# A change to a kernel

A Trainium2 kernel in Tile. Each change is traced through the code before it is run; then its result is given, and at the end why.

## The inputs

From the reference program:

~~~python
D_MODEL = 1024
BATCH = 1
SEQ = 2048
DEPTH = 2
HEAD_DIM = 64
N_Q_HEADS = 8
N_KV_HEADS = 2
Q_PER_KV = N_Q_HEADS // N_KV_HEADS
ATTN_WIDTH = N_Q_HEADS * HEAD_DIM
KV_WIDTH = N_KV_HEADS * HEAD_DIM
WINDOW = 128
ATTN_BLOCK = 128
ROPE_DIM = HEAD_DIM // 4
ROPE_THETA = 500000.0
N_SG_GROUPS = 8
SG_GROUP_DIM = 64
SG_WIDTH = N_SG_GROUPS * SG_GROUP_DIM
SG_CHUNK = 128
EVEN_GATE_WIDTH = ATTN_WIDTH + SG_WIDTH
EVEN_SPLITS = tuple(int(s) for s in np.cumsum([ATTN_WIDTH, KV_WIDTH, KV_WIDTH, SG_WIDTH, SG_WIDTH]))
EVEN_IN_WIDTH = EVEN_SPLITS[-1] + EVEN_GATE_WIDTH
RNN_WIDTH = D_MODEL
RNN_HEADS = 8
RNN_HEAD_DIM = RNN_WIDTH // RNN_HEADS
CONV_WIDTH = 4
CONV_PAD = (2, 1)
RG_LRU_C = 8.0
ODD_IN_WIDTH = 2 * RNN_WIDTH
N_EVEN = (DEPTH + 1) // 2
N_ODD = DEPTH // 2
DEEPNORM_ALPHA = (2 * DEPTH) ** 0.25
DEEPNORM_BETA = (8 * DEPTH) ** -0.25
LN_EPS = 1e-5
NEG_INF = -1e30
kernel_name = "hybrid_swa_gmlp_rglru_deepnorm_encoder"
_first_inputs = setup_inputs
~~~

The reference program's inputs, by name, type and shape:

~~~text
x: float32 [1, 2048, 1024]
c: float32 [1, 1024]
positions: int32 [1, 2048]
ada_w: float32 [2, 1024, 3072]
ada_b: float32 [2, 3072]
ln_g: float32 [2, 1024]
ln_b: float32 [2, 1024]
ev_w_in: float32 [1, 1024, 2816]
ev_w_out: float32 [1, 1024, 1024]
ev_sink: float32 [1, 8]
ev_sg_ln_g: float32 [1, 512]
ev_sg_ln_b: float32 [1, 512]
ev_sg_w: float32 [1, 8, 128, 128]
ev_sg_b: float32 [1, 8, 128]
od_w_in: float32 [1, 1024, 2048]
od_conv_w: float32 [1, 4, 1024]
od_conv_b: float32 [1, 1024]
od_w_a: float32 [1, 2, 8, 128, 128]
od_b_a: float32 [1, 2, 1024]
od_w_x: float32 [1, 2, 8, 128, 128]
od_b_x: float32 [1, 2, 1024]
od_lam: float32 [1, 2, 1024]
od_w_out: float32 [1, 1024, 1024]
~~~

## The kernel

This version passes the check below. Parts that the changes do not touch are left out, as marked.

~~~python
from contextlib import ExitStack
import concourse.bass as bass
import concourse.tile as tile
from concourse import mybir
from concourse._compat import with_exitstack
F32 = mybir.dt.float32
F32R = mybir.dt.float32r
I32 = mybir.dt.int32
AF = mybir.ActivationFunctionType
ALU = mybir.AluOpType
AX = mybir.AxisListType
PSUM = bass.MemoryType.PSUM
DRAM = bass.MemoryType.DRAM
S = 2048
D = 1024
KD = D // 128
C = 512
NT = S // C
ALPHA = 4.0 ** 0.25
EPS = 1e-5
BIG = 8e30
INV_FREQ = (1.0, 0.1939227432012558, 0.03760603070259094, 0.007292664609849453, 0.0014142135623842478,
            0.00027424818836152554, 5.3182957344688475e-05, 1.0313385246263351e-05)
PI = 3.14159265358979323846
PI_CLAMP = 3.1415925
BATCH = 2
NEL = 6
def two_pi_pieces(scale):
    from fractions import Fraction
    two_pi = Fraction("6.283185307179586476925286766559005768394338798750211641949889") * scale
    e = 0
    while Fraction(2) ** e <= two_pi:
        e += 1
    pieces = []
    rest = two_pi
    for _ in range(5):
        e -= 12
        n = int(rest / Fraction(2) ** e)
        pieces.append(float(n * Fraction(2) ** e))
        rest -= n * Fraction(2) ** e
    return pieces
@with_exitstack
def kernel_body(
    ctx: ExitStack,
    tc: tile.TileContext,
    x: bass.AP,
    c: bass.AP,
# ... lines 48 to 63 left out
    od_b_a: bass.AP,
    od_w_x: bass.AP,
    od_b_x: bass.AP,
    od_lam: bass.AP,
    od_w_out: bass.AP,
    out: bass.AP,
):
    nc = tc.nc
    act = nc.scalar.activation
    tt = nc.vector.tensor_tensor
    ts = nc.vector.tensor_scalar
    stt = nc.vector.scalar_tensor_tensor
    load = nc.sync.dma_start
    store = nc.sync.dma_start
    xs = x[0]
    left = nc.default_side
    right = "right" if left == "left" else "left"
    def pool(stack, name, side=None, bufs=1, space=None):
        kw = {} if space is None else {"space": space}
        if side is not None:
            kw["side"] = side
        return stack.enter_context(tc.tile_pool(name=name, bufs=bufs, reuse_waits="tile", **kw))
    const = pool(ctx, "const")
    dram = ctx.enter_context(tc.tile_pool(name="scratch", bufs=1, space=DRAM))
    h_d = []
    o_d = []
    for t in range(NT):
        h_d.append([])
        for i in range(2):
            hd = dram.tile([128, KD, C], F32, name=f"h_d{t}_{i}")
            h_d[t].append(hd)
        od = dram.tile([128, 4, C], F32, name=f"o_d{t}")
        o_d.append(od)
    x1_d = dram.tile([S, D], F32, name="x1_d")
    y_d = dram.tile([128, KD, S], F32, name="y_d")
    b_d = dram.tile([128, KD, S], F32, name="b_d")
    wo_d = []
    for i in range(16):
        wd = dram.tile([128, 2, C], F32, name=f"wo_d{i}")
        wo_d.append(wd)
    w_d = []
    for i in range(40):
        wd = dram.tile([128, 2, C], F32, name=f"w_d{i}")
        w_d.append(wd)
    ident = const.tile([128, 128], F32, name="ident")
    ident_r = const.tile([128, 128], F32R, name="ident_r")
    ones = const.tile([128, 128], F32, name="ones")
    nhalf = const.tile([128, 8], F32, name="nhalf")
    cond = const.tile([128, KD], F32, name="cond")
    vcol0 = const.tile([128, 56], F32, name="vcol0")
    vcol1 = const.tile([128, 88], F32, name="vcol1")
    shift = const.tile([128, 2, KD], F32, name="shift")
    scale = const.tile([128, 2, KD], F32, name="scale")
    psp = const.tile([128, 16], F32, name="psp")
    nsp = const.tile([128, 16], F32, name="nsp")
    hbx = const.tile([128, 16], F32, name="hbx")
    carry_f = const.tile([128, KD], F32, name="carry_f")
    halo_x = const.tile([128, KD, 4], F32, name="halo_x")
    halo_g = const.tile([128, KD, 2], F32, name="halo_g")
    first_h = const.tile([128, NT, KD], F32, name="first_h")
    first_a = const.tile([128, NT, KD], F32, name="first_a")
    def rsqrt_eps(dst, src, mul):
        n = dst.shape[-1]
        nc.gpsimd.tensor_scalar(out=dst, in0=src, scalar1=mul, scalar2=EPS, op0=ALU.mult, op1=ALU.add)
        nc.gpsimd.tensor_tensor(out=dst, in0=dst, in1=nhalf[:, 0:n], op=ALU.pow)
    def split(hi, lo, src):
        act(out=hi, in_=src, func=AF.Copy)
        tt(out=lo, in0=src, in1=hi.bitcast(F32), op=ALU.subtract)
    def mm3(ps, ahi, alo, bhi, blo, first, last):
        nc.tensor.matmul(ps, lhsT=ahi, rhs=bhi, start=first, stop=False)
        nc.tensor.matmul(ps, lhsT=ahi, rhs=blo, start=False, stop=False)
        nc.tensor.matmul(ps, lhsT=alo, rhs=bhi, start=False, stop=last)
    def bank(p, tag, shape=(128, C)):
        t = p.tile(list(shape), F32, tag=tag, name=tag)
        return t
    def modulation(mp, pp, tag, layer, part, n, gate=None):
        c0 = part * D + n * C
        acc = mp.tile([128, C], F32, tag="macc", bufs=2, name="macc")
        for k2 in range(KD // 2):
            aw = mp.tile([128, 2, C], F32, tag=tag, name="aw")
# ... lines 144 to 150 left out
        ps = bank(*pp)
        if part == 2:
            brow = mp.tile([1, C], F32, tag="brow", bufs=1, name="brow")
# ... lines 154 to 167 left out
    sa = ctx.enter_context(ExitStack())
    sb = ExitStack()
    ap = pool(sb, "attn", right)
    pj = pool(sb, "apj", bufs=2, space=PSUM)
# ... lines 172 to 177 left out
    posi = ap.tile([16, 128], I32, name="posi")
    load(out=posi, in_=positions.rearrange("o (b p) -> (o b) p", p=128))
    crow = ap.tile([8, 128], F32, name="crow")
# ... lines 181 to 185 left out
    vrow0 = ap.tile([56, 128], F32, name="vrow0")
# ... lines 187 to 189 left out
    nsink = ap.tile([128, 8], F32, name="nsink")
    nc.gpsimd.dma_start(out=nsink, in_=ev_sink.broadcast_to([128, 8]))
    ps = bank(px, "px")
    nc.tensor.transpose(ps[:, 0:8], crow, ident[0:8, 0:8])
    act(out=cond, in_=ps[:, 0:8], func=AF.Silu)
    class Ring:
        def __init__(self, p, tag, bufs):
            self.p, self.t, self.b = p, tag, bufs
        def tile(self, shape, dt, tag=None, bufs=None, name=None):
            if tag == "aw":
                tag, bufs = self.t, self.b
            r = self.p.tile(shape, dt, tag=tag, bufs=bufs, name=name)
            return r
    def modulation_rows(n):
        c0 = D + n * C
        ps = bank(pj, "pj")
        for k2 in range(KD // 2):
            aw = ap.tile([128, 2, C], F32, tag="P", bufs=4, name="awr")
# ... lines 208 to 211 left out
        row = ap.tile([1, C], F32, tag="qs", bufs=1, name="mrow")
        act(out=row, in_=ps[0:1, :], func=AF.Copy)
        ps = bank(psc, "psc")
# ... lines 215 to 218 left out
        stt(out=scale[:, 0, 4 * n:4 * n + 4], in0=ps[:, 0:4], scalar=1.0, in1=vcol0[:, v0:v0 + 4], op0=ALU.add,
            op1=ALU.add)
    cos_t = ap.tile([128, 16, 8], F32, name="cos_t")
    sin_t = ap.tile([128, 16, 8], F32, name="sin_t")
    mask = ap.tile([128, 384], F32, name="mask")
    posf = ap.tile([16, 128], F32, name="posf")
    nc.vector.tensor_copy(posf, posi)
    ps = bank(px, "px")
    nc.tensor.transpose(ps[:, 0:16], posf, ident[0:16, 0:16])
    ang = ap.tile([128, 16, 8], F32, name="ang")
    for i in range(8):
        ts(out=ang[:, :, i], in0=ps[:, 0:16], scalar1=INV_FREQ[i], scalar2=None, op0=ALU.mult)
    angl = ap.tile([128, 16, 8], F32, name="angl")
    turn = ap.tile([128, 16, 8], F32, name="turn")
    tmp = ap.tile([128, 16, 8], F32, name="tmp")
# ... lines 234 to 236 left out
        ts(out=turn, in0=ang, scalar1=1.0 / (2.0 * PI * lev), scalar2=magic, op0=ALU.mult, op1=ALU.add)
        ts(out=turn, in0=turn, scalar1=-magic, scalar2=None, op0=ALU.add)
# ... lines 239 to 241 left out
    tt(out=ang, in0=ang, in1=angl, op=ALU.add)
    ts(out=turn, in0=ang, scalar1=PI, scalar2=-2.0 * PI, op0=ALU.is_gt, op1=ALU.mult)
    ts(out=tmp, in0=ang, scalar1=-PI, scalar2=2.0 * PI, op0=ALU.is_lt, op1=ALU.mult)
    tt(out=ang, in0=ang, in1=turn, op=ALU.add)
    tt(out=ang, in0=ang, in1=tmp, op=ALU.add)
    ts(out=ang, in0=ang, scalar1=PI_CLAMP, scalar2=-PI_CLAMP, op0=ALU.min, op1=ALU.max)
    act(out=sin_t, in_=ang, func=AF.Sin)
    stt(out=turn, in0=ang, scalar=-1.0, in1=ang, op0=ALU.mult, op1=ALU.max)
    ts(out=turn, in0=turn, scalar1=-1.0, scalar2=PI / 2.0, op0=ALU.mult, op1=ALU.add)
    act(out=cos_t, in_=turn, func=AF.Sin)
    ps = bank(px, "px")
# ... lines 253 to 258 left out
    wqh = jp.tile([128, KD, 768], F32R, name="wqh")
    wql = jp.tile([128, KD, 768], F32R, name="wql")
    for k in range(KD):
        raw = jp.tile([128, 768], F32, tag="raw", bufs=2, name="raw")
        load(out=raw, in_=ev_w_in[0, k * 128:k * 128 + 128, 0:768])
        split(wqh[:, k], wql[:, k], raw)
    ts(out=nsink, in0=nsink, scalar1=-1.0, scalar2=None, op0=ALU.mult)
# ... lines 266 to 270 left out
    kT = ap.tile([128, 3, S], F32R, name="kT")
    vt = ap.tile([128, S // 128, 128], F32, name="vt")
    NB = S // 128
# ... lines 274 to 276 left out
    def build(u):
        t, uu = divmod(u, 2)
        hT = ([], [])
        for k2 in range(4):
            xp = jp.tile([128, 2, 256], F32, tag="xp", bufs=2, name="xp")
            load(out=xp, in_=xs[u * 256:u * 256 + 256, k2 * 256:k2 * 256 + 256].rearrange("(b p) f -> p b f", p=128))
            hi = jp.tile([128, 2, 256], F32R, tag="act", bufs=18, name="hhi")
            lo = jp.tile([128, 2, 256], F32R, tag="act", bufs=18, name="hlo")
# ... lines 285 to 288 left out
            h = jp.tile([128, 2, 256], F32, tag="hm", bufs=2, name="hm")
# ... lines 290 to 300 left out
    def project(blk):
        if blk >= NB:
            return
        hT = hTs[blk // 2]
        sl = slice(blk % 2 * 128, blk % 2 * 128 + 128)
# ... lines 306 to 312 left out
        qk = ap.tile([128, 10, 64], F32, tag="qk", bufs=4, name="qk")
# ... lines 314 to 317 left out
        rot = ap.tile([128, 4, 10, 8], F32, tag="rot", bufs=2, name="rot")
# ... lines 319 to 331 left out
        ks = ap.tile([128, 3, 128], F32R, tag="ks", bufs=2, name="ks")
# ... lines 333 to 335 left out
        tt(out=ks[:, 2, :].rearrange("p (k d) -> p k d", k=2), in0=kf, in1=kd[:, :, 0, :].bitcast(F32),
           op=ALU.subtract)
        ps = bank(px, "px")
# ... lines 339 to 342 left out
    def window(blk):
        lo_b = max(blk - 1, 0)
        return lo_b, min(blk + 2, NB) - lo_b
    def scores(blk):
# ... lines 347 to 349 left out
        W = nb * 128
# ... lines 351 to 353 left out
        qs = ap.tile([128, 8, 128], F32R, tag="qs", bufs=1, name="qs")
        qt = ap.tile([128, 8, 128], F32R, tag="qT", bufs=2, name="qT")
        nm = ap.tile([128, 8], F32, tag="nm", bufs=2, name="nm")
        rs = ap.tile([128, 8], F32, tag="rs", bufs=2, name="rs")
        es = ap.tile([128, 8], F32, tag="es", bufs=2, name="es")
        P = []
# ... lines 360 to 367 left out
        for kv in range(2):
            hs = slice(4 * kv, 4 * kv + 4)
            p = ap.tile([128, 4, 384], F32, tag="P", bufs=4, name="P")
# ... lines 371 to 391 left out
    def values(blk):
        lo_b, nb = window(blk)
        P = Pb.pop(blk)
        ops = bank(po, "po")
        for j in range(nb):
# ... lines 397 to 400 left out
            pt = ap.tile([128, 2, C], F32, tag="PT", bufs=2, name="PT")
            if j % 2 == 0:
                act(out=pt, in_=ps, func=AF.Copy)
            else:
                nc.vector.tensor_copy(pt, ps)
            for kv in range(2):
                nc.tensor.matmul(ops[64 * kv:64 * kv + 64, :], lhsT=vt[:, lo_b + j, 64 * kv:64 * kv + 64],
                                 rhs=pt[:, kv], start=(j == 0), stop=(j == nb - 1))
        t, b = divmod(blk, 4)
        o = ap.tile([128, 4, 128], F32, tag="oq", bufs=2, name="oq")
        act(out=o, in_=ops.rearrange("p (g n) -> p g n", g=4), func=AF.Copy)
        store(out=o_d[t][:, :, b * 128:b * 128 + 128], in_=o)
    build(0)
    project(0)
# ... lines 415 to 418 left out
    for blk in range(NB):
        scores(blk + 1)
        values(blk)
        project(blk + 3)
        if blk % 2 == 0 and blk + 4 < NB:
            build((blk + 4) // 2)
        if blk + 3 == NB - 1:
            spj.close()
    sb.close()
    cp = pool(sa, "work", left)
    pj = pool(sa, "pj", bufs=4, space=PSUM)
    pm = pool(sa, "pm", bufs=4, space=PSUM)
    def act_pair():
        hi = cp.tile([128, 2, C], F32R, tag="act", bufs=13, name="ahi")
        lo = cp.tile([128, 2, C], F32R, tag="act", bufs=13, name="alo")
        return hi, lo
    def wunit(srcs, perm=False):
        raw = cp.tile([128, C], F32, tag="raw", bufs=3, name="raw")
        for dst, src in srcs(raw):
            load(out=dst, in_=src)
        hl = cp.tile([128, 2, C], F32R, tag="hl", bufs=8, name="hl")
        if perm:
            v = [hl[:, i].rearrange("p (i u d) -> p i u d", u=2, i=4) for i in range(2)]
            split(v[0], v[1], raw.rearrange("p (u i d) -> p i u d", u=2, i=4))
        else:
            split(hl[:, 0], hl[:, 1], raw)
        return hl
    def banks():
        return [bank(pj, "pj") for _ in range(4)]
    def job_cm(unit, hT):
        ps = banks()
        for k in range(KD):
            hl = unit(k)
            for i in range(4):
                sl = slice(i * 128, i * 128 + 128)
                mm3(ps[i], hl[:, 0, sl], hl[:, 1, sl], hT[0][k], hT[1][k], k == 0, k == KD - 1)
        return ps
    def job_tm(unit, hT):
        ps = banks()
        for k in range(KD):
            hl = unit(k)
            for b in range(4):
                sl = slice(b * 128, b * 128 + 128)
                mm3(ps[b], hT[0][k][:, sl], hT[1][k][:, sl], hl[:, 0], hl[:, 1], k == 0, k == KD - 1)
        return ps
    def norm_rows(p, z, dst, g_bc, b_bc):
        st6 = p.tile([128, 2, 6], F32, tag="st6", bufs=2, name="st6")
        for n in range(2):
            nc.vector.bn_stats(st6[:, n, :], z[:, n * C:n * C + C])
        mv = p.tile([128, 2], F32, tag="mv", bufs=2, name="mv")
        nc.vector.bn_aggr(mv, st6.rearrange("p a b -> p (a b)"))
        rstd = p.tile([128, 1], F32, tag="rstd", bufs=2, name="rstd")
        rsqrt_eps(rstd, mv[:, 1:2], 1.0)
        stt(out=z, in0=z, scalar=mv[:, 0:1], in1=g_bc, op0=ALU.subtract, op1=ALU.mult)
        stt(out=z, in0=z, scalar=rstd, in1=b_bc, op0=ALU.mult, op1=ALU.add)
        store(out=dst, in_=z)
    sd = ExitStack()
    bp = pool(sd, "sgate", right)
    g_bc = bp.tile([128, D], F32, name="g_bc")
    b_bc = bp.tile([128, D], F32, name="b_bc")
    gate0 = bp.tile([128, D], F32, name="gate0")
    gate1 = bp.tile([128, D], F32, name="gate1")
    gates = (gate0, gate1)
    load(out=g_bc, in_=ln_g[0:1, :].broadcast_to([128, D]))
    load(out=b_bc, in_=ln_b[0:1, :].broadcast_to([128, D]))
    wsT = bp.tile([128, 8, 128], F32, name="wsT")
    bias_sg = bp.tile([128, 4, 128], F32, name="bias_sg")
    for g in range(2):
        wr = bp.tile([128, 4, 128], F32, tag="wsr", bufs=1, name="wsr")
        load(out=wr, in_=ev_sg_w[0, 4 * g:4 * g + 4].rearrange("g p q -> p g q"))
        ps = bank(pm, "pm")
        for i in range(4):
            nc.tensor.transpose(ps[:, i * 128:i * 128 + 128], wr[:, i, :], ident)
        act(out=wsT[:, 4 * g:4 * g + 4, :], in_=ps.rearrange("p (g n) -> p g n", g=4), func=AF.Copy)
    bs = ev_sg_b.rearrange("o (i u) p -> u o i p", u=2)
    for u in range(2):
        load(out=bias_sg[64 * u:64 * u + 64], in_=bs[u].broadcast_to([64, 4, 128]))
    ps = bank(pm, "pm")
    for u in range(2):
        nc.tensor.matmul(ps[64 * u:64 * u + 64, :], lhsT=ones[:, 0:64],
                         rhs=wsT.rearrange("p (i u) n -> p u i n", u=2)[:, u], start=True, stop=True)
    for i in range(4):
        stt(out=bias_sg[:, i, :], in0=ps[:, i * 128:i * 128 + 128], scalar=vcol0[:, 52 + i:53 + i],
            in1=bias_sg[:, i, :], op0=ALU.mult, op1=ALU.add)
    def cols(w, c0):
        return lambda k: (lambda raw: [(raw, w[k * 128:k * 128 + 128, c0:c0 + C])])
    def out_rows(w, c0):
        def f(k):
            if k < 4:
                return lambda raw: [(raw[64 * u:64 * u + 64], w[256 * u + 64 * k:256 * u + 64 * k + 64, c0:c0 + C])
                                    for u in range(2)]
            return lambda raw: [(raw, w[k * 128:k * 128 + 128, c0:c0 + C])]
        return f
    w0 = ev_w_in[0]
    w1 = ev_w_out[0]
    def load_hT(t):
        hT = ([], [])
        for k2 in range(4):
            hi, lo = act_pair()
            nc.gpsimd.dma_start(out=hi, in_=h_d[t][0][:, 2 * k2:2 * k2 + 2, :])
            nc.gpsimd.dma_start(out=lo, in_=h_d[t][1][:, 2 * k2:2 * k2 + 2, :])
            for j in range(2):
                hT[0].append(hi[:, j])
                hT[1].append(lo[:, j])
        return hT
    def put_y(y, slot, yt, yp):
        split(yp[0][:, slot % 2], yp[1][:, slot % 2], yt)
        y[0][slot] = yp[0][:, slot % 2]
        y[1][slot] = yp[1][:, slot % 2]
    def sgate(t, hT):
        cs = cols(w0, 1280)
        ps = job_tm(lambda k: wunit(cs(k)), hT)
        sv = []
        for b in range(4):
            pv = ps[b].rearrange("p (g d) -> p g d", g=8)
            mu = bp.tile([128, 8], F32, tag="mu", bufs=2, name="mu")
            nc.vector.tensor_reduce(out=mu, in_=pv, axis=AX.X, op=ALU.add)
            ts(out=mu, in0=mu, scalar1=-1.0 / 64.0, scalar2=None, op0=ALU.mult)
            v = bp.tile([128, 8, 64], F32, tag="sv", bufs=5, name="sv")
            sv.append(v)
            tt(out=v, in0=pv, in1=mu[:, :, None].to_broadcast([128, 8, 64]), op=ALU.add)
            sq = bp.tile([128, 8, 64], F32, tag="sq", bufs=2, name="sq")
            act(out=sq, in_=v, func=AF.Square)
            var = bp.tile([128, 8], F32, tag="var", bufs=2, name="var")
            nc.vector.tensor_reduce(out=var, in_=sq, axis=AX.X, op=ALU.add)
            rsqrt_eps(var, var, 1.0 / 64.0)
            tt(out=v, in0=v, in1=var[:, :, None].to_broadcast([128, 8, 64]), op=ALU.mult)
        gu = bp.tile([128, 4, C], F32, tag="gu", bufs=1, name="gu")
        cg = cols(w0, 2304)
        ps = job_cm(lambda k: wunit(cg(k)), hT)
        for i in range(4):
            act(out=gu[:, i], in_=ps[i], func=AF.Silu)
        cu = cols(w0, 768)
        ps = job_cm(lambda k: wunit(cu(k)), hT)
        for i in range(4):
            tt(out=gu[:, i], in0=ps[i], in1=gu[:, i], op=ALU.mult)
        y = ([None] * 8, [None] * 8)
        for i in range(4):
            ps = bank(pm, "pm")
            for b in range(4):
                for u in range(2):
                    nc.tensor.matmul(ps[64 * u:64 * u + 64, b * 128:b * 128 + 128], lhsT=sv[b][:, 2 * i + u, :],
                                     rhs=wsT[:, 2 * i + u, :], start=True, stop=True)
            yt = bp.tile([128, 4, 128], F32, tag="yt", bufs=2, name="yt")
            stt(out=yt, in0=ps.rearrange("p (b n) -> p b n", b=4), scalar=vcol0[:, 48 + i:49 + i],
                in1=bias_sg[:, i:i + 1, :].to_broadcast([128, 4, 128]), op0=ALU.mult, op1=ALU.add)
            yt = yt.rearrange("p b n -> p (b n)")
            tt(out=yt, in0=yt, in1=gu[:, i], op=ALU.mult)
            if i % 2 == 0:
                yp = act_pair()
            put_y(y, 4 + i, yt, yp)
        ca = cols(w0, 1792)
        ps = job_cm(lambda k: wunit(ca(k), perm=True), hT)
        for i in range(4):
            o = bp.tile([128, C], F32, tag="o", bufs=2, name="o")
            load(out=o, in_=o_d[t][:, i, :])
            yt = bp.tile([128, C], F32, tag="yt", bufs=2, name="yt2")
            act(out=yt, in_=ps[i], func=AF.Silu)
            tt(out=yt, in0=yt, in1=o, op=ALU.mult)
            if i % 2 == 0:
                yp = act_pair()
            put_y(y, i, yt, yp)
        return y
    def project_out(t, y):
        zt = []
        for b in range(4):
            z = bp.tile([128, D], F32, tag="z", bufs=5, name="z")
            load(out=z, in_=xs[t * C + b * 128:t * C + b * 128 + 128, :])
            zt.append(z)
        for n in range(2):
            cw = out_rows(w1, n * C)
            ps = job_tm(lambda k: wunit(cw(k)), y)
            for b in range(4):
                gz = bp.tile([128, C], F32, tag="gz", bufs=2, name="gz")
                tt(out=gz, in0=ps[b], in1=gate0[:, n * C:n * C + C], op=ALU.mult)
                zs = zt[b][:, n * C:n * C + C]
                stt(out=zs, in0=zs, scalar=ALPHA, in1=gz, op0=ALU.mult, op1=ALU.add)
        for b in range(4):
            r = t * C + b * 128
            norm_rows(bp, zt[b], x1_d[r:r + 128, :], g_bc, b_bc)
    def build1(t):
        hT = ([], [])
        for k2 in range(4):
            hi, lo = act_pair()
            for j in range(2):
                k = 2 * k2 + j
                xp = cp.tile([128, 4, 128], F32, tag="xp", bufs=2, name="xp")
                load(out=xp, in_=x1_d[t * C:t * C + C, k * 128:k * 128 + 128].rearrange("(b p) f -> p b f", p=128))
                ps = bank(pm, "pm")
                for b in range(4):
                    nc.tensor.transpose(ps[:, b * 128:b * 128 + 128], xp[:, b, :], ident)
                h = cp.tile([128, C], F32, tag="hm", bufs=2, name="hm")
                act(out=h, in_=ps, func=AF.Identity, scale=scale[:, 1, k:k + 1], bias=shift[:, 1, k:k + 1])
                split(hi[:, j], lo[:, j], h)
                hT[0].append(hi[:, j])
                hT[1].append(lo[:, j])
        return hT
    def prepare(i):
        raw = bp.tile([128, C], F32, tag="praw", bufs=2, name="praw")
        hl = bp.tile([128, 2, C], F32R, tag="phl", bufs=2, name="phl")
        if i < 16:
            n, k = divmod(i, KD)
            load(out=raw, in_=od_w_out[0, k * 128:k * 128 + 128, n * C:n * C + C])
            tt(out=raw, in0=raw, in1=gate1[:, n * C:n * C + C], op=ALU.mult)
            dst = wo_d[i]
        elif i < 48:
            n, k = divmod(i - 16, KD)
            load(out=raw, in_=od_w_in[0, k * 128:k * 128 + 128, n * C:n * C + C])
            dst = w_d[i - 16]
        else:
            g = i - 48
            v = raw.rearrange("p (e m n) -> p e m n", e=2, m=2)
            load(out=v[:, :, 0, :], in_=od_w_a[0, :, g].rearrange("e i j -> i e j"))
            load(out=v[:, :, 1, :], in_=od_w_x[0, :, g].rearrange("e i j -> i e j"))
            dst = w_d[i - 16]
        split(hl[:, 0], hl[:, 1], raw)
        store(out=dst, in_=hl.bitcast(F32))
    def vectors1():
        vrow1 = bp.tile([88, 128], F32, name="vrow1")
        load(out=vrow1[0:32], in_=od_conv_w.rearrange("o j (k p) -> (o j k) p", p=128))
        load(out=vrow1[32:40], in_=od_conv_b.rearrange("o (k p) -> (o k) p", p=128))
        load(out=vrow1[40:56], in_=od_b_a.rearrange("o e (k p) -> (o e k) p", p=128))
        load(out=vrow1[56:72], in_=od_b_x.rearrange("o e (k p) -> (o e k) p", p=128))
        load(out=vrow1[72:88], in_=od_lam.rearrange("o e (k p) -> (o e k) p", p=128))
        ps = bank(pm, "pm")
        nc.tensor.transpose(ps[:, 0:88], vrow1, ident[0:88, 0:88])
        act(out=vcol1, in_=ps[:, 0:88], func=AF.Copy)
        lam = vcol1[:, 72:88]
        la = bp.tile([128, 16], F32, name="la")
        lb = bp.tile([128, 16], F32, name="lb")
        ly = bp.tile([128, 16], F32, name="ly")
        l2 = bp.tile([128, 16], F32, name="l2")
        ts(out=la, in0=lam, scalar1=-1.0, scalar2=None, op0=ALU.mult)
        tt(out=lb, in0=la, in1=lam, op=ALU.min)
        nc.gpsimd.memset(ly, 2.718281828459045)
        nc.gpsimd.tensor_tensor(out=lb, in0=ly, in1=lb, op=ALU.pow)
        ts(out=ly, in0=lb, scalar1=2.0, scalar2=None, op0=ALU.add)
        nc.vector.reciprocal(ly, ly)
        tt(out=ly, in0=ly, in1=lb, op=ALU.mult)
        tt(out=l2, in0=ly, in1=ly, op=ALU.mult)
        ts(out=lb, in0=l2, scalar1=1.0 / 15.0, scalar2=1.0 / 13.0, op0=ALU.mult, op1=ALU.add)
        for d in (11, 9, 7, 5, 3, 1):
            tt(out=lb, in0=lb, in1=l2, op=ALU.mult)
            ts(out=lb, in0=lb, scalar1=1.0 / d, scalar2=None, op0=ALU.add)
        tt(out=lb, in0=lb, in1=ly, op=ALU.mult)
        ts(out=lb, in0=lb, scalar1=2.0, scalar2=None, op0=ALU.mult)
        stt(out=lb, in0=la, scalar=0.0, in1=lb, op0=ALU.max, op1=ALU.add)
        ts(out=psp, in0=lb, scalar1=8.0, scalar2=None, op0=ALU.mult)
        ts(out=nsp, in0=lb, scalar1=-8.0, scalar2=None, op0=ALU.mult)
        ts(out=hbx, in0=vcol1[:, 56:72], scalar1=0.5, scalar2=None, op0=ALU.mult)
    mods = {0: [(0, 2, 0), (0, 2, 1)], 1: [(1, 2, 0), (1, 2, 1), (1, 0, 0)], 2: [(1, 0, 1), (1, 1, 0), (1, 1, 1)]}
    prep = {0: range(16, 32), 1: range(32, 48), 2: list(range(48, 56)) + list(range(8)), 3: range(8, 16)}
    hT = load_hT(0)
    for t in range(NT):
        y = sgate(t, hT)
        for m in mods.get(t, []):
            modulation(Ring(bp, "aw", 2), (pm, "pm"), "aw", *m, gate=gates[m[0]])
        hT = load_hT(t + 1) if t + 1 < NT else build1(0)
        project_out(t, y)
        if t == 0:
            vectors1()
        for i in prep[t]:
            prepare(i)
    sd.close()
    se = ExitStack()
    rp = pool(se, "rnn", right)
    zero = rp.tile([128, 516], F32, name="zero")
    nc.gpsimd.memset(zero, 0.0)
    nc.gpsimd.memset(halo_x, 0.0)
    nc.gpsimd.memset(halo_g, 0.0)
    WM = 514
    def el(tag, bufs, dt=F32, w=WM):
        t = rp.tile([128, w], dt, tag=tag, bufs=bufs, name=tag)
        return t
    def after(ins, preds):
        for p in preds:
            tc.add_manual_dep(ins.ins, p.ins.name,
                              mybir.DependencyInfo(mybir.DependencyClass.NoSync, mybir.DependencyReason.DATA),
                              reason="table order")
    def unit1(i):
        hl = cp.tile([128, 2, C], F32R, tag="hl", bufs=8, name="hl")
        nc.gpsimd.dma_start(out=hl, in_=w_d[i])
        return hl
    def job1(hT, c0):
        return job_cm(lambda k: unit1(c0 // C * KD + k), hT)
    def span(t):
        j0 = 2 if t == 0 else 0
        return j0, (514 if t == NT - 1 else 512) - j0
    def x_job(t, hT, s):
        X = []
        for i, p in enumerate(job1(hT, s * C)):
            g = 4 * s + i
            xt = el("X", 5, w=520)
            act(out=xt[:, 4:516], in_=p, func=AF.Copy)
            nc.gpsimd.tensor_copy(xt[:, 0:4], halo_x[:, g, :])
            if t == NT - 1:
                nc.gpsimd.memset(xt[:, 516:518], 0.0)
            else:
                nc.gpsimd.tensor_copy(halo_x[:, g, :], xt[:, 512:516])
            X.append(xt)
        return X
    def g_job(t, hT, s):
        G = []
        for i, p in enumerate(job1(hT, D + s * C)):
            g = 4 * s + i
            sg = el("sg", 2, w=C)
            act(out=sg, in_=p, func=AF.Tanh, scale=0.5)
            gt = el("G", 5)
            stt(out=gt[:, 2:514], in0=sg, scalar=1.0, in1=p, op0=ALU.add, op1=ALU.mult)
            nc.gpsimd.tensor_copy(gt[:, 0:2], halo_g[:, g, :])
            if t < NT - 1:
                nc.gpsimd.tensor_copy(halo_g[:, g, :], gt[:, 512:514])
            G.append(gt)
        return G
    state = {"last": []}
    def front(t, s, X):
        j0, W = span(t)
        w = slice(j0, j0 + W)
        pieces = [(j0, W)] if W <= C else [(0, 256), (256, W - 256)]
        res = []
        for g0 in range(0, 4, BATCH):
            sig, tab, root = [], [], []
            ra, T, ii = {}, {}, {}
            for i in range(g0, g0 + BATCH):
                g = 4 * s + i
                xt = X[i]
                xc = el("xc", 4)
                ts(out=xc[:, w], in0=xt[:, w], scalar1=vcol1[:, g:g + 1], scalar2=vcol1[:, 32 + g:33 + g],
                   op0=ALU.mult, op1=ALU.add)
                for j in range(1, 4):
                    stt(out=xc[:, w], in0=xt[:, j0 + j:j0 + j + W], scalar=vcol1[:, 8 * j + g:8 * j + g + 1],
                        in1=xc[:, w], op0=ALU.mult, op1=ALU.add)
                xhi = el("xhi", 2, F32R)
                xlo = el("xlo", 2, F32R)
                split(xhi[:, w], xlo[:, w], xc[:, w])
                hl = unit1(32 + g)
                for e in range(2):
                    q = 8 * e + g
                    ra[i, e] = el("ra", NEL)
                    T[i, e] = el("T", NEL)
                    ii[i, e] = el("ii", NEL)
                    for m in range(2):
                        for p0, n in pieces:
                            p = bank(pm, "pm")
                            sl = slice((2 * e + m) * 128, (2 * e + m) * 128 + 128)
                            mm3(p[:, 0:n], hl[:, 0, sl], hl[:, 1, sl], xhi[:, p0:p0 + n], xlo[:, p0:p0 + n], True,
                                True)
                            if m == 0:
                                r = act(out=ra[i, e][:, p0:p0 + n], in_=p[:, 0:n], func=AF.Sigmoid,
                                        bias=vcol1[:, 40 + q:41 + q])
                                after(r, state["last"])
                                sig.append(r)
                            else:
                                r = act(out=ii[i, e][:, p0:p0 + n], in_=p[:, 0:n], func=AF.Tanh, scale=0.5,
                                        bias=hbx[:, q:q + 1])
                                after(r, state["last"])
                                tab.append(r)
                    r = act(out=T[i, e][:, w], in_=ra[i, e][:, w], func=AF.Tanh, scale=psp[:, q:q + 1])
                    tab.append(r)
                    stt(out=ii[i, e][:, w], in0=ii[i, e][:, w], scalar=1.0, in1=xc[:, w], op0=ALU.add, op1=ALU.mult)
            for i in range(g0, g0 + BATCH):
                for e in range(2):
                    q = 8 * e + 4 * s + i
                    r = act(out=ra[i, e][:, w], in_=ra[i, e][:, w], func=AF.Exp, scale=nsp[:, q:q + 1])
                    after(r, sig)
                    tab.append(r)
                    a2 = el("a2", 2)
                    tt(out=a2[:, w], in0=ra[i, e][:, w], in1=ra[i, e][:, w], op=ALU.mult)
                    stt(out=T[i, e][:, w], in0=a2[:, w], scalar=1.0, in1=T[i, e][:, w], op0=ALU.add, op1=ALU.mult)
            for i in range(g0, g0 + BATCH):
                g = 4 * s + i
                for e in range(2):
                    t_, a_, b_ = T[i, e][:, w], ra[i, e][:, w], ii[i, e][:, w]
                    r = act(out=t_, in_=t_, func=AF.Sqrt, scale=0.25)
                    after(r, tab)
                    root.append(r)
                    tt(out=b_, in0=b_, in1=t_, op=ALU.mult)
                    if e == 0:
                        nc.vector.tensor_tensor_scan(out=t_, data0=a_, data1=b_,
                                                     initial=0.0 if t == 0 else carry_f[:, g:g + 1], op0=ALU.mult,
                                                     op1=ALU.add)
                        nc.gpsimd.tensor_copy(carry_f[:, g:g + 1], T[i, 0][:, j0 + W - 1:j0 + W])
                    else:
                        nc.vector.tensor_tensor_scan(out=t_[:, ::-1], data0=a_[:, ::-1], data1=b_[:, ::-1],
                                                     initial=0.0, op0=ALU.mult, op1=ALU.add)
                        nc.gpsimd.tensor_copy(first_h[:, t, g:g + 1], T[i, 1][:, j0:j0 + 1])
                        if t < NT - 1:
                            nc.vector.tensor_tensor_scan(out=b_[:, ::-1], data0=a_[:, ::-1],
                                                         data1=zero[:, w][:, ::-1], initial=1.0, op0=ALU.mult,
                                                         op1=ALU.add)
                            nc.gpsimd.tensor_copy(first_a[:, t, g:g + 1], ii[i, 1][:, j0:j0 + 1])
                tt(out=T[i, 0][:, w], in0=T[i, 0][:, w], in1=T[i, 1][:, w], op=ALU.add)
                res.append((T[i, 0], ii[i, 1]))
            state["last"] = root
        return res
    y3 = ([], [])
    def back(t, s, res, G):
        j0, W = span(t)
        w = slice(j0, j0 + W)
        tok = slice(t * C - 2 + j0, t * C - 2 + j0 + W)
        for i in range(4):
            g = 4 * s + i
            y, A = res[i]
            stt(out=y[:, w], in0=y[:, w], scalar=0.5, in1=G[i][:, w], op0=ALU.mult, op1=ALU.mult)
            if t == NT - 1:
                store(out=y_d[:, g, t * C - 2:t * C], in_=y[:, 0:2])
                if i % 2 == 0:
                    yp = act_pair()
                split(yp[0][:, i % 2], yp[1][:, i % 2], y[:, 2:514])
                y3[0].append(yp[0][:, i % 2])
                y3[1].append(yp[1][:, i % 2])
            else:
                store(out=y_d[:, g, tok], in_=y[:, w])
                stt(out=A[:, w], in0=A[:, w], scalar=0.5, in1=G[i][:, w], op0=ALU.mult, op1=ALU.mult)
                store(out=b_d[:, g, tok], in_=A[:, w])
    for t in range(NT):
        if t < NT - 1:
            for s in range(2):
                X = x_job(t, hT, s)
                if s == 1:
                    nxt = build1(t + 1)
                f = front(t, s, X)
                back(t, s, f, g_job(t, hT, s))
            hT = nxt
        else:
            X = x_job(t, hT, 0)
            f0 = front(t, 0, X)
            X = x_job(t, hT, 1)
            f1 = front(t, 1, X)
            back(t, 0, f0, g_job(t, hT, 0))
            back(t, 1, f1, g_job(t, hT, 1))
    se.close()
    op = pool(ctx, "outp", right)
    g_bc = op.tile([128, D], F32, name="g_bc1")
    b_bc = op.tile([128, D], F32, name="b_bc1")
# ... lines 854 to 856 left out
    for k in range(KD):
        w = op.tile([128, 2, 2, C], F32R, name=f"wo{k}")
        wo.append(w)
    cr = op.tile([128, NT, KD], F32, name="cr")
    for t in range(NT - 2, -1, -1):
        if t == NT - 2:
            nc.vector.tensor_copy(cr[:, t], first_h[:, t + 1])
        else:
            tt(out=cr[:, t], in0=first_a[:, t + 1], in1=cr[:, t + 1], op=ALU.mult)
            tt(out=cr[:, t], in0=cr[:, t], in1=first_h[:, t + 1], op=ALU.add)
    def load_y(t):
        if t == NT - 1:
            return y3
        y = ([], [])
        for k2 in range(4):
            yt = op.tile([128, 2, C], F32, tag="yt", bufs=2, name="yt")
            load(out=yt, in_=y_d[:, 2 * k2:2 * k2 + 2, t * C:t * C + C])
            bt = op.tile([128, 2, C], F32, tag="bt", bufs=2, name="bt")
            n = C if t < NT - 2 else C - 2
            load(out=bt[:, :, 0:n], in_=b_d[:, 2 * k2:2 * k2 + 2, t * C:t * C + n])
            for j in range(2):
                k = 2 * k2 + j
                for u, c0, c1 in ((t, 0, C - 2), (t + 1, C - 2, C)):
                    if u < NT - 1:
                        stt(out=yt[:, j, c0:c1], in0=bt[:, j, c0:c1], scalar=cr[:, u, k:k + 1],
                            in1=yt[:, j, c0:c1], op0=ALU.mult, op1=ALU.add)
            hi, lo = act_pair()
            split(hi, lo, yt)
# ... lines 885 to 888 left out
    def finish(t, b, z):
        r = t * C + b * 128
        norm_rows(op, z, out[0, r:r + 128, :], g_bc, b_bc)
    def residual_tile(t, b):
        r = t * C + b * 128
        z = op.tile([128, D], F32, tag="z", bufs=4, name="z")
        load(out=z, in_=x1_d[r:r + 128, :])
        return z
    def unit_out(i):
        hl = cp.tile([128, 2, C], F32R, tag="hl", bufs=8, name="hl")
        nc.gpsimd.dma_start(out=hl, in_=wo_d[i])
        return hl
    def resident(n, k):
        nc.gpsimd.dma_start(out=wo[k][:, n], in_=wo_d[n * KD + k])
        return wo[k][:, n]
    zt = [residual_tile(NT - 1, b) for b in range(4)]
    for n in range(2):
        cs = slice(n * C, n * C + C)
        ps = job_tm(unit_out if n == 0 else lambda k: resident(1, k), y3)
        for b in range(4):
            stt(out=zt[b][:, cs], in0=zt[b][:, cs], scalar=ALPHA, in1=ps[b], op0=ALU.mult, op1=ALU.add)
    for b in range(4):
        finish(NT - 1, b, zt[b])
    for k in range(KD):
        resident(0, k)
    for t in range(NT - 2, -1, -1):
        y = load_y(t)
        for b in range(4):
            z = residual_tile(t, b)
            sl = slice(b * 128, b * 128 + 128)
            for n in range(2):
                ps = bank(pj, "pj")
                cs = slice(n * C, n * C + C)
                for k in range(KD):
                    mm3(ps, y[0][k][:, sl], y[1][k][:, sl], wo[k][:, n, 0], wo[k][:, n, 1], k == 0, k == KD - 1)
                stt(out=z[:, cs], in0=z[:, cs], scalar=ALPHA, in1=ps, op0=ALU.mult, op1=ALU.add)
            finish(t, b, z)
_INS = ["x", "c", "positions", "ada_w", "ada_b", "ln_g", "ln_b", "ev_w_in", "ev_w_out", "ev_sink", "ev_sg_ln_g",
        "ev_sg_ln_b", "ev_sg_w", "ev_sg_b", "od_w_in", "od_conv_w", "od_conv_b", "od_w_a", "od_b_a", "od_w_x",
        "od_b_x", "od_lam", "od_w_out"]
_OUTS = [((1, 2048, 1024), "float32")]
def kernel(**inputs):
    import numpy as _np
    import concourse.bacc as _bacc
    import concourse.tile as _tile
    from concourse import mybir as _mybir
    from concourse.bass_utils import run_bass_kernel_spmd as _run
    nc = _bacc.Bacc("TRN2", target_bir_lowering=False, num_devices=1)
    arrays, args = {}, []
    for name in _INS:
        a = _np.ascontiguousarray(inputs[name])
        arrays[f"in_{name}_dram"] = a
        args.append(nc.dram_tensor(f"in_{name}_dram", a.shape, _mybir.dt.from_np(a.dtype), kind="ExternalInput").ap())
    for i, (shape, dtype) in enumerate(_OUTS):
        dt = _mybir.dt.from_np(_np.dtype(dtype))
        args.append(nc.dram_tensor(f"out_{i}_dram", shape, dt, kind="ExternalOutput").ap())
    with _tile.TileContext(nc) as tc:
        kernel_body(tc, *args)
    r = _run(nc, [arrays], core_ids=[0])
    got = tuple(r.results[0][f"out_{i}_dram"] for i in range(len(_OUTS)))
    return got[0]
~~~

## The check

Each version is built for the chip and then run in the instruction-level simulator with its race detector on. The run must end, and the outputs must be finite and agree with the reference within bounds. A version can fail by a data race, a semaphore race, a deadlock, NaN or inf, wrong values, a read of memory that it has not written, or a refusal by the build. The simulator fills memory that was never written with NaN and refuses most reads of bytes that still belong to an earlier tile. Tile gives a tile its slot at its first write; tiles of one tag take their slots in the order in which the code first writes them, while other ready work may be reordered; a deadlock over slots is found when the kernel is built.

## Change 1, to the kernel above

~~~diff
--- before.py
+++ after.py
@@ -24,7 +24,7 @@
 PI = 3.14159265358979323846
 PI_CLAMP = 3.1415925
 BATCH = 2
-NEL = 6
+NEL = 8
 def two_pi_pieces(scale):
     from fractions import Fraction
     two_pi = Fraction("6.283185307179586476925286766559005768394338798750211641949889") * scale
@@ -67,6 +67,8 @@
     od_lam: bass.AP,
     od_w_out: bass.AP,
     out: bass.AP,
+    upto=9,
+    dbg=None,
 ):
     nc = tc.nc
     act = nc.scalar.activation
@@ -425,6 +427,10 @@
         if blk + 3 == NB - 1:
             spj.close()
     sb.close()
+    if dbg is not None and upto == 1:
+        for t in range(NT):
+            store(out=dbg['o'][t], in_=o_d[t])
+        return
     cp = pool(sa, "work", left)
     pj = pool(sa, "pj", bufs=4, space=PSUM)
     pm = pool(sa, "pm", bufs=4, space=PSUM)
@@ -679,6 +685,9 @@
             vectors1()
         for i in prep[t]:
             prepare(i)
+    if dbg is not None and upto == 2:
+        store(out=dbg['x1'], in_=x1_d)
+        return
     sd.close()
     se = ExitStack()
     rp = pool(se, "rnn", right)
@@ -709,7 +718,8 @@
         for i, p in enumerate(job1(hT, s * C)):
             g = 4 * s + i
             xt = el("X", 5, w=520)
-            act(out=xt[:, 4:516], in_=p, func=AF.Copy)
+            with tc.high_priority():
+                act(out=xt[:, 4:516], in_=p, func=AF.Copy)
             nc.gpsimd.tensor_copy(xt[:, 0:4], halo_x[:, g, :])
             if t == NT - 1:
                 nc.gpsimd.memset(xt[:, 516:518], 0.0)
@@ -717,27 +727,32 @@
                 nc.gpsimd.tensor_copy(halo_x[:, g, :], xt[:, 512:516])
             X.append(xt)
         return X
+    state = {"last": [], "pend": []}
     def g_job(t, hT, s):
         G = []
         for i, p in enumerate(job1(hT, D + s * C)):
             g = 4 * s + i
+            gt = el("G", 5)
+            with tc.high_priority():
+                act(out=gt[:, 2:514], in_=p, func=AF.Copy)
             sg = el("sg", 2, w=C)
-            act(out=sg, in_=p, func=AF.Tanh, scale=0.5)
-            gt = el("G", 5)
-            stt(out=gt[:, 2:514], in0=sg, scalar=1.0, in1=p, op0=ALU.add, op1=ALU.mult)
+            r = act(out=sg, in_=gt[:, 2:514], func=AF.Tanh, scale=0.5)
+            after(r, state["last"])
+            state["pend"].append(r)
+            stt(out=gt[:, 2:514], in0=sg, scalar=1.0, in1=gt[:, 2:514], op0=ALU.add, op1=ALU.mult)
             nc.gpsimd.tensor_copy(gt[:, 0:2], halo_g[:, g, :])
             if t < NT - 1:
                 nc.gpsimd.tensor_copy(halo_g[:, g, :], gt[:, 512:514])
             G.append(gt)
         return G
-    state = {"last": []}
     def front(t, s, X):
         j0, W = span(t)
         w = slice(j0, j0 + W)
         pieces = [(j0, W)] if W <= C else [(0, 256), (256, W - 256)]
         res = []
         for g0 in range(0, 4, BATCH):
-            sig, tab, root = [], [], []
+            sig, tab, root = [], state["pend"], []
+            state["pend"] = []
             ra, T, ii = {}, {}, {}
             for i in range(g0, g0 + BATCH):
                 g = 4 * s + i
~~~

### Trace

1. The diff, hunk by hunk.
 - `NEL = 8`: slots of tags `ra`, `T`, `ii` in pool `rnn` go from 6 to 8 each.
 - `upto=9, dbg=None`: two defaulted arguments.
 - Two early returns guarded by `dbg is not None`.
 - `x_job`: the Copy from a `pj` bank into `X` goes under `tc.high_priority()`.
 - `state` moves up and gains `"pend"`.
 - `g_job`: the bank is copied into `gt[:, 2:514]` first. Tanh then reads `gt`, gets `after(r, state["last"])` and is recorded in `pend`; the `stt` now works in place on `gt`.
 - `front`: `tab` starts from `state["pend"]`, which is then replaced by an empty list.

2. Debug arguments. `kernel_body(tc, *args)` passes 23 inputs and one output, so `dbg` stays None and neither return is taken. The kernel runs whole.

3. Space in the rnn phase, bytes per partition.
 - `work`: act 13 x 4096 = 53248, raw 6144, hl 8 x 4096 = 32768, xp 4096, hm 4096; together 100352.
 - `rnn`: zero 2064, X 5 x 2080 = 10400, sg 4096, G 5 x 2056 = 10280, xc 8224, xhi and xlo 8224, ra/T/ii 24 x 2056 = 49344, a2 4112; together 96744.
 - Printed constants: about 2976.

 The total is about 200072, plus under 1 KiB of padding. The Trainium skill's SBUF page gives about 208 KiB usable, 212992 bytes, so close to 12 KB stays free. Space holds on the printed tiles.

4. Operands in `g_job`. ScalarE reads fp32 PSUM and writes SBUF in the Copy. Tanh reads 512 columns of SBUF into `sg`, which is 512 wide. The `stt` has `in0=sg` and `in1=gt[:, 2:514]`, both from partition 0 and of equal width, and its output exactly overlays `in1`. Columns 0:2 come from `halo_g`, which was memset. For `t < NT - 1` the halo is refilled from `gt[:, 512:514]` after the `stt` and after the read of the old halo in the code, so the value carried is still the product. Arithmetic is unchanged: (tanh(p/2)+1)·p. Each bank is now freed by one Copy.

5. Is any name used before it exists? `after` and `el` are defined above `x_job`, and `state` now stands before `g_job`. `state["pend"]` is filled by `g_job` and read at the head of each batch in `front`. On the first trip both lists are empty. Names resolve.

6. Order edges for t = 0, 1, 2. The call is `back(t, s, f, g_job(t, hT, s))` after `f = front(...)`. For t=0, s=0, `last` holds the Sqrts of batch 1 of front(0,0), so the four gate Tanhs follow those Sqrts. They then enter `tab` of front(0,1) batch 0, whose Sqrts follow them. Nothing points backwards.

 Slots of `T` there: front(0,0) batch 0 takes 4. Its two `T[i,1]` are freed after the final `tt` add and the `first_h` copy; its two `T[i,0]` stay live in `res`. Batch 1 takes 4, so the peak is 6 of 8. front(0,1) finds up to 4 held by `res`, but these are freed by back(0,0), whose gates wait only on front(0,0). That loop drains.

7. The last trip, t = 3, has another order: `f0 = front(t, 0, X)`, `X = x_job(t, hT, 1)`, `f1 = front(t, 1, X)`, and only then `back(t, 0, f0, g_job(t, hT, 0))`. When `g_job(3, hT, 0)` is traced, `state["last"]` is no longer that of f0. `state["last"] = root` at the end of f1's second batch (i = 2, 3) has replaced it. So every gate Tanh of s = 0 is ordered after the Sqrts of front(3,1) batch 1.

8. Do the `T` slots allow front(3,1) to reach those Sqrts without back(3,0)?
 - After front(3,0): `T[0..3,0]` are in f0 and are read by back's `stt` and the store and `split` after it. 4 live, 4 free.
 - front(3,1) batch 0: `act(out=T[i, e][:, w], ... func=AF.Tanh ...)` first-writes four tiles, giving 8 of 8. Its Sqrts, scans and adds then run, freeing the two `T[i,1]`; the two `T[i,0]` remain for f1. 6 live, 2 free.
 - front(3,1) batch 1: `T[2,0]` and `T[2,1]` take the last two slots. `T[3,0]` finds 8 of 8 occupied.

9. Who could free a slot for `T[3,0]`?
 - f0's four: back(3,0) must run. Its `stt` reads `G[i][:, w]`, which is written by the gate `stt`, which reads `sg` from the gate Tanh. By step 7 that Tanh is after batch 1's Sqrts.
 - f1's two: back(3,1) likewise needs `g_job(3, hT, 1)`, with the same `last`.
 - `T[2,1]`: freed after its scan, copy and add, all after its own Sqrt. That Sqrt has `after(r, tab)`, and `tab` contains the Tanhs writing `T[3,0]` and `T[3,1]`.
 - `T[2,0]`: kept for back(3,1).

 Batch 1's Sqrts all wait for the Tanh into `T[3,0]`, and every slot that Tanh could use waits for those Sqrts. The cycle is closed.

10. Can reordering break it, as in the version before? There, with 6 slots, f1 also ran short, but the gate Tanh had no manual edge. g_job(3,0) and back(3,0) could therefore run ahead of front(3,1) and free f0's `T` tiles. The new `after(r, state["last"])` removes exactly that freedom. The demand is 4 + 2 + 4 = 10 slots against 8. `high_priority` moves only the Copies into `X` and `gt`, which free PSUM banks and no `T` slot.

11. Other tags at that point. `ra` and `ii` are not kept past the scans in the last tile (back ignores `A` when t == 3), so they peak at 8 or less. `G` at 5 and `sg` at 2 add nothing needed for the cycle.

12. Weighing: the values, operands, names and space show no fault. The slot cycle on `T` at t = 3 holds on every schedule, because it consists of slot counts and fixed edges, and the scheduler meets it before anything is simulated. The forecast is a deadlock found at build, in front(3,1), at the first write of the seventh `T` tile.

Verdict before the run: it deadlocks (chance of passing: 5 in 100).

### Result

The version deadlocked.

~~~text
DeadlockException: Deadlock detected!
Tile G_13764 (needed by I-13769, InstTensorCopy from kernel.py::743) is waiting for a slot of tag 'G' (without tag= or offset=, a tile's tag is its name) of pool 'rnn' (bufs=5); all of that tag's slots are held by G_13598, G_13604, G_13610, G_13616, G_13758.
Tile T_13399 (needed by I-13421, InstActivation from kernel.py::791) is waiting for a slot of tag 'T' (without tag= or offset=, a tile's tag is its name) of pool 'rnn' (bufs=8); all of that tag's slots are held by T_12738, T_12799, T_12894, T_12955, T_13182, T_13243, T_13338, T_13363.
If the tiles on a line above must be live at the same time, raise bufs= for their tag or give some of them another tag.
  line 960, in kernel: with _tile.TileContext(nc) as tc:
~~~

## Trying a fix

Steps 8 and 9 found it: T_13399 is the waiting `T[3,0]`, and the eight listed holders are their 4 + 2 + 2 tiles. G_13764 waits behind `back(3, 0)`, hence on the same cycle. Step 10's ten `T` slots must be supplied; `ra` and `ii` need none.

~~~diff
--- before.py
+++ after.py
@@ -771,5 +771,5 @@
                     q = 8 * e + g
                     ra[i, e] = el("ra", NEL)
-                    T[i, e] = el("T", NEL)
+                    T[i, e] = el("T", NEL + 2)
                     ii[i, e] = el("ii", NEL)
                     for m in range(2):
~~~

Ten slots hold four tiles of `f0`, two of `f1`'s first batch and four of its second, so the last Sqrts run, then the gate Tanhs and `back(3, 0)`, which frees `G`. Two tiles add 4112 bytes, about 204184 in all, under about 208 KiB. `act` stays within 13: eight for `hT`, four for `back(3, 0)`, the rest after the last projection's matmuls. A fault hidden behind the deadlock is the remaining, small risk. Chance of passing: 90 in 100.

The patched version passed the check.

The run confirms that ten slots of tag `T` let the build order the last tile and that the outputs agree; it does not show the live peak, and the patched version was not run on a chip. The patch cures the fault, keeps the whole change and adds no order. It gives up 4112 bytes per partition. Tracing `g_job(t, hT, 0)` before `front(t, 1, X)` would be another place, untested.

## Why change 1 failed

A tile waits for its first write while all slots of its tag are held, so a manual edge must not put the release of every one of those slots behind that write. The waiting rule comes from the message, the edges from the code. The kernel before the change had `NEL = 6` but no edge on the gate Tanhs, so `back(3, 0)` could run early and free its `T` tiles.

On a chip. The build stops while the instructions are being ordered, so no program exists and nothing reaches a chip.

The trace in hindsight. The forecast of the trace was right. Steps 7 to 9 decided it, and the message confirms eight held `T` tiles and one waiting for an InstActivation. Step 10's count of ten fits the patched version, which passed with that many. The recount of space, 100352 + 96744 + 2976 = 200072 bytes, agrees, and the two added tiles stayed within what was free. Step 11 holds too: the waiting `G` tile is a consequence, not part of what closes the cycle. The deciding steps rested on printed lines. Step 6's peak of 6 is only the number that front(0,0) needs: batch 1's `T` writes are ordered after batch 0's Sqrts but not after its scans and adds, so up to 8 may be live there. The verdict does not rest on it.

To carry over. When a change adds a manual ordering edge to instructions that must run before held tiles can be freed, trace each trip, above all one whose call order differs, count the slots still held there, and check whether the edge's sources need one of those slots.
